# A change to a kernel

A Trainium2 kernel in raw Bass. Each change is traced through the code before it is run; then its result is given, and at the end why.

## The inputs

From the reference program:

~~~python
D_MODEL = 1024
BATCH = 1
SEQ = 128
DEPTH = 1
DEC_BATCH = 1
DEC_SEQ = 512
PAST_LEN = 128
GRID_W = 64
CONV_WIDTH = D_MODEL // 2
DN_HEADS = 4
DN_DK = (D_MODEL // 2) // DN_HEADS
DN_DV = (D_MODEL // 2) // DN_HEADS
DN_KEY = DN_HEADS * DN_DK
DN_VAL = DN_HEADS * DN_DV
CHUNK = 64
D_FF = 2816
N_MOD = 9
EPS = 1e-6
PROJ_DIM = 3 * CONV_WIDTH + 2 * DN_KEY + 2 * DN_VAL + 4 * DN_HEADS
SPLITS = [CONV_WIDTH, 2 * CONV_WIDTH, 3 * CONV_WIDTH,
          3 * CONV_WIDTH + 2 * DN_KEY + DN_VAL,
          3 * CONV_WIDTH + 2 * DN_KEY + 2 * DN_VAL]
kernel_name = "hybrid_conv_gdn_macaron_diffusion_step"
_drawn_inputs = setup_inputs
def setup_inputs(seed: int = 0) -> dict:
    key = jax.random.key(seed)
    ks = jax.random.split(key, 24)
    nrm = lambda k, shape, s: jax.random.normal(k, shape, jnp.float32) * s
    gain = lambda k, shape: 1.0 + 0.02 * jax.random.normal(k, shape, jnp.float32)
    dt = jnp.exp(jax.random.uniform(ks[15], (DEPTH, 2, DN_HEADS), jnp.float32,
                                    np.log(1e-3), np.log(1e-1)))
    return {
        "x_prompt": nrm(ks[0], (BATCH, SEQ, D_MODEL), 1.0),
        "x_sample": nrm(ks[1], (DEC_BATCH, DEC_SEQ, D_MODEL), 1.0),
        "state_dn_fwd": nrm(ks[2], (DEC_BATCH, DEPTH, DN_HEADS, DN_DK, DN_DV), 1.0),
        "state_dn_bwd": nrm(ks[3], (DEC_BATCH, DEPTH, DN_HEADS, DN_DK, DN_DV), 1.0),
        "c": nrm(ks[4], (DEC_BATCH, D_MODEL), 1.0),
        "c_ctx": nrm(ks[5], (D_MODEL,), 1.0),
        "w_ada": nrm(ks[6], (DEPTH, D_MODEL, N_MOD * D_MODEL), 0.5 * D_MODEL ** -0.5),
        "b_ada": nrm(ks[7], (DEPTH, N_MOD * D_MODEL), 0.02),
        "norm_ffn1": gain(ks[8], (DEPTH, D_MODEL)),
        "w_ffn1_in": nrm(ks[9], (DEPTH, D_MODEL, 2 * D_FF), D_MODEL ** -0.5),
        "w_ffn1_out": nrm(ks[10], (DEPTH, D_FF, D_MODEL), D_FF ** -0.5),
        "norm_mix": gain(ks[11], (DEPTH, D_MODEL)),
        "w_mix_in": nrm(ks[12], (DEPTH, D_MODEL, PROJ_DIM), D_MODEL ** -0.5),
        "conv_w": nrm(ks[13], (DEPTH, 3, CONV_WIDTH), 3 ** -0.5),
        "dn_conv_w": nrm(ks[14], (DEPTH, 3, 2 * DN_KEY + DN_VAL), 3 ** -0.5),
        "dn_a_log": jnp.log(jax.random.uniform(ks[16], (DEPTH, 2, DN_HEADS), jnp.float32, 1.0, 16.0)),
        "dn_dt_bias": dt + jnp.log(-jnp.expm1(-dt)),
        "dn_norm": gain(ks[17], (DEPTH, DN_DV)),
        "w_mix_out": nrm(ks[18], (DEPTH, CONV_WIDTH + DN_VAL, D_MODEL), (CONV_WIDTH + DN_VAL) ** -0.5),
        "norm_ffn2": gain(ks[19], (DEPTH, D_MODEL)),
        "w_ffn2_in": nrm(ks[20], (DEPTH, D_MODEL, 2 * D_FF), D_MODEL ** -0.5),
        "w_ffn2_out": nrm(ks[21], (DEPTH, D_FF, D_MODEL), D_FF ** -0.5),
        "norm_final": gain(ks[22], (D_MODEL,)),
    }
def setup_inputs(seed=0):
    import zlib
    import numpy as np
    out = dict(_drawn_inputs(seed))
    spreads = {}
    factors = {'state_dn_bwd': 2.887,
     'norm_ffn1': 8.0,
     'dn_norm': 64.0,
     'norm_ffn2': 21.738,
     'norm_final': 7.935}
    for name, (base, spread) in spreads.items():
        noise = np.random.default_rng([zlib.crc32(name.encode()), seed]).standard_normal(out[name].shape)
        drawn = base * np.exp(spread * noise) if base else spread * noise
        out[name] = __import__('jax').numpy.asarray(drawn.astype(out[name].dtype))
    for name, factor in factors.items():
        out[name] = (out[name] * factor).astype(out[name].dtype)
    return out
~~~

## The kernel

This version passes the check below. Parts that the changes do not touch are left out, as marked.

~~~python
from contextlib import ExitStack
import numpy as np
import concourse.bass as bass
from concourse import mybir
F32 = mybir.dt.float32
F32R = mybir.dt.float32r
BF16 = mybir.dt.bfloat16
ALU = mybir.AluOpType
ACT = mybir.ActivationFunctionType
P = 128
D = 1024
KD = D // P
TP, TS = 128, 512
T = TP + TS
TH = T // 2
NC = T // P
# ... lines 17 to 19 left out
HEADS = 4
CW = D // 2
# ... lines 22 to 25 left out
BS = 16
LEV0 = 4
LEVELS = 3
BPC = P // BS
GROUPS_DN = 2 * NC
HPL = BPC * (BS * P + BS)
PREP0 = 15
# ... lines 33 to 37 left out
U_MI = U_F1O + 3 * KD
U_MO = U_MI + 28
U_F2I = U_MO + KD
# ... lines 41 to 50 left out
C_ID, C_TRI, C_LEV, C_BLK = 0, P, 3 * P, 3 * P + 2 * LEVELS * P
C_NEG = C_BLK + P
C_SUB = C_NEG + 2 * P
NCONST = C_SUB + BS * BS
def constants():
# ... lines 56 to 58 left out
    for d in range(2):
        a, b = (j, i) if d == 0 else (i, j)
        out[:, C_TRI + d * P:C_TRI + (d + 1) * P] = a <= b
        for m in range(LEVELS):
            s = LEV0 + m
            joined = (a >> s) + 1 == (b >> s)
            c = C_LEV + (d * LEVELS + m) * P
            out[:, c:c + P] = -1.0 * (joined & ((b >> s) % 2 == 1))
        out[:, C_NEG + d * P:C_NEG + (d + 1) * P] = np.where(a <= b, 0.0, NEG)
    out[:, C_BLK:C_BLK + P] = j // BS == i // BS
    out[:, C_SUB:] = (np.eye(BS) - np.triu(np.ones((BS, BS)), 1)).reshape(1, -1)
    return out
def hybrid_layer(nc, x_prompt, x_sample, state_f, state_b, c, c_ctx, w_ada, b_ada, norm1, w1i, w1o, norm_mix,
                 w_mi, conv_w, dn_conv_w, a_log, dt_bias, dn_norm, w_mo, norm2, w2i, w2o, norm_f, consts,
                 y_prompt, y_sample, s_out_f, s_out_b):
    ctx = ExitStack()
    with ctx:
        sem = lambda name: ctx.enter_context(nc.semaphore(name))
        place = {"at": 16512}
        def sb(name, shape, dt, at=None):
            size = int(np.prod(shape[1:])) * (2 if dt == BF16 else 4)
            if at is None:
                at = place["at"]
                place["at"] += (size + 31) // 32 * 32
            return nc.alloc_sbuf_tensor_at(name, shape, dt, offset=at)
        x = sb("x", [P, KD, T], F32)
        at_h = place["at"]
        h_hi = sb("h_hi", [P, KD, T + 2], F32R)
        h_lo = sb("h_lo", [P, KD, T + 2], F32R)
        at_g = place["at"]
# ... lines 89 to 103 left out
        ident = sb("ident", [P, P], F32)
# ... lines 105 to 111 left out
        xin = sb("xin", [P, NC, D], F32, at=at_g)
        vrow = sb("vrow", [NROWS, P], F32, at=at_g + 20 * KB)
        brow = sb("brow", [9 * KD, P], F32, at=at_g + 20 * KB + 512)
        at_ada = at_g + (KF + 8) * 4 * T
# ... lines 116 to 119 left out
        assert at_ada + ADA * 8 * KB + 2048 + 1024 <= at_g + 2 * KF * 4 * T
        B = 4 * T
        qkv = sb("qkv", [P, 12, T], F32, at=at_g)
        zs = sb("zs", [P, 4, T], F32, at=at_g + 12 * B)
        yc = sb("yc", [P, 4, T], F32, at=at_g + 16 * B)
        ot = sb("ot", [P, HEADS, T], F32, at=at_g + 20 * B)
        wab = sb("wab", [P, KD, NAB], F32, at=at_g + 20 * B)
        wab_2 = sb("wab_2", [P, KD, 2, NAB], F32R, at=at_g + 20 * B + 512)
        abt = sb("abt", [2 * NAB, T + 2], F32, at=at_g + 20 * B + 1536)
        negf = sb("negf", [P, 2, P], F32, at=at_g + 22 * B)
        ktok = sb("ktok", [P, NC, CW], F32, at=at_g + 24 * B)
        vtok = sb("vtok", [P, NC, CW], F32, at=at_g + 28 * B)
        ss = sb("ss", [P, 4, T], F32, at=at_g + 36 * B)
        cc = sb("cc", [P, T], F32, at=at_g + 40 * B)
        uu = sb("uu", [P, T], F32, at=at_g + 41 * B)
        cv = sb("cv", [P, T], F32, at=at_g + 42 * B)
# ... lines 136 to 144 stand in the diff
            gsm[name] = sb("s_" + name, [P, 2, NC, HEADS], F32, at=off)
            off += 160
        off = at_g + 22 * B + 1024
        for name, width in (("ab", NC * NAB), ("adt", 16)):
            gsm[name] = sb(name, [P, width], F32, at=off)
            off += 4 * width
        spots = [at_g + 24 * B + 2048 * i for i in range(10)]
        per = lambda name: [sb(f"{name}{d}", [P, HEADS, P], F32, at=spots.pop(0)) for d in range(2)]
        DT = per("DT")
        gtri = DT
        Erow, LTp, QKp, qgp = per("Erow"), per("LTp"), per("QKp"), per("qgp")
        spots = [at_g + 20 * B + 2048 * i for i in range(2)]
# ... lines 157 to 163 stand in the diff
        kg, VN, VD, Sa, Sb, Sc = (per(n) for n in ("kg", "VN", "VD", "Sa", "Sb", "Sc"))
        keep = lambda name, n: nc.dram_tensor(name, [NC, 2, n], F32).ap()
        d_lt = keep("d_lt", HEADS * HPL)
        d_qk, d_qg, d_ke = keep("d_qk", P * CW), keep("d_qg", P * CW), keep("d_ke", P * CW)
        d_rt = nc.dram_tensor("d_rt", [NC, 2, 2, P * HEADS * BS], F32).ap()
# ... lines 169 to 175 stand in the diff
        yo_lo = sb("yo_lo", [P, 4, T], F32R, at=at_g + 28 * B)
        xg = sb("xg", [P, 2, T], F32, at=at_h + 2 * B)
        rfin = sb("rfin", [P, NC], F32, at=at_h + 5 * B)
        yo = sb("yo", [P, NC, D], F32, at=at_h + 8 * B)
        ps = [ctx.enter_context(nc.psum_tensor(f"ps{i}", [P, 512], F32)) for i in range(8)]
        acc = [[ps[2 * s][:, 0:TH], ps[2 * s + 1][:, 0:TH]] for s in (0, 1, 3)]
        accw = [[ps[2 * s][:, 0:TH], ps[2 * s + 1][:, 0:TH + 2]] for s in (0, 1, 3)]
# ... lines 183 to 186 left out
        in_x, in_vec, in_wab, in_adt, in_tri, in_lev = (sem(n) for n in (
            "in_x", "in_vec", "in_wab", "in_adt", "in_tri", "in_lev"))
# ... lines 189 to 210 left out
        cv_rdy, qs_rdy, q2_rdy, ssm, ss_rdy, st_rdy, qn_rdy = (sem(n) for n in (
            "cv_rdy", "qs_rdy", "q2_rdy", "ssm", "ss_rdy", "st_rdy", "qn_rdy"))
        cc_rdy, u_rdy, uc_rdy, y_rdy, z_rdy = (sem(n) for n in ("cc_rdy", "u_rdy", "uc_rdy", "y_rdy", "z_rdy"))
        wab_h, wab_rdy, ab_mm, ab_ev, ab_tr, ab_rdy = (sem(n) for n in (
            "wab_h", "wab_rdy", "ab_mm", "ab_ev", "ab_tr", "ab_rdy"))
        tok_tr, tok_evA, tok_evB = sem("tok_tr"), sem("tok_evA"), sem("tok_evB")
        act_g, dve_g, gsum, gates = sem("act_g"), sem("dve_g"), sem("gsum"), sem("gates")
        pair = lambda n: [sem(f"{n}{d}") for d in range(2)]
        gtri_rdy, row_rdy, erow_rdy, rowm, kk_rdy, dt_rdy, lt_rdy, qk_rdy = (pair(n) for n in (
            "gtri_rdy", "row_rdy", "erow_rdy", "rowm", "kk_rdy", "dt_rdy", "lt_rdy", "qk_rdy"))
        nt_rdy, x_mm, xm_rdy, tr_mm, t_rdy, rr_rdy = (pair(n) for n in (
            "nt_rdy", "x_mm", "xm_rdy", "tr_mm", "t_rdy", "rr_rdy"))
        in_rt = [pair("in_rt_even"), pair("in_rt_odd")]
        st_lt, st_qk, st_rt, in_lt, in_qk = (pair(n) for n in (
            "st_lt", "st_qk", "st_rt", "in_lt", "in_qk"))
# ... lines 226 to 244 left out
        def _(sp):
# ... lines 246 to 288 left out
            def prep_store(g):
                n, d = divmod(g, 2)
                sp.wait_ge(lt_rdy[d], n + 1)
                sp.dma_start(view(d_lt[n, d], [[P, P], [HPL, HEADS], [1, P]]), LTp[d][:, :, :]).then_inc(st_lt[d], 16)
                sp.wait_ge(qk_rdy[d], n + 1)
                sp.dma_start(view(d_qk[n, d], [[CW, P], [1, CW]]), QKp[d][:, :, :]).then_inc(st_qk[d], 16)
                if n > 0:
                    sp.wait_ge(qg_rdy[d], n)
                    sp.dma_start(view(d_qg[n, d], [[CW, P], [1, CW]]), qgp[d][:, :, :]).then_inc(st_qk[d], 16)
                    sp.dma_start(view(d_ke[n, d], [[CW, P], [1, CW]]), kep[d][:, :, :]).then_inc(st_qk[d], 16)
            def batch(b):
                return [(n, d, 64 * d + 32 * (n % 2)) for n in range(2 * b, min(2 * b + 2, NC)) for d in range(2)]
            def pack(b):
                if b > 0:
                    sp.wait_ge(solved, b)
                for n, d, p0 in batch(b):
                    sp.wait_ge(st_lt[d], 16 * (n + 1))
                    sp.dma_start(sub["u"][p0:p0 + 32, :, :], view(d_lt[n, d], [[BS * P + BS, 32], [P, BS], [1, BS]])
                                 ).then_inc(pk_in, 16)
            def unpack(b):
                sp.wait_ge(solved, b + 1)
                for n, d, p0 in batch(b):
                    for kind in range(2):
                        src = sub["x" if kind == d else "xt"]
                        sp.dma_start(view(d_rt[n, d, kind], [[BS * BS, 32], [1, BS * BS]]), src[p0:p0 + 32, :, :]
                                     ).then_inc(st_rt[d], 16)
            for n in range(28):
                col = strip_col(n)
                load_w(U_MI + n, n % 2, w_mi_v[:, :, col:col + P], KD)
                if n == 1:
                    sp.wait_ge(mm_done, U_MI)
                    sp.dma_start(wab[:, :, :], w_mi_v[:, :, AB0:AB0 + NAB]).then_inc(in_wab, 16)
                    sp.dma_start(tri[:, :, :], consts[:, C_TRI:C_TRI + 2 * P].rearrange("p (a b) -> p a b", a=2)
                                 ).then_inc(in_tri, 16)
                    sp.dma_start(negf[:, :, :], consts[:, C_NEG:C_NEG + 2 * P].rearrange("p (a b) -> p a b", a=2)
                                 ).then_inc(in_tri, 16)
                    sp.dma_start(sub["mask"][:, :, :], consts[:, C_SUB:C_SUB + BS * BS].rearrange(
                        "p (a b) -> p a b", a=BS)).then_inc(in_tri, 16)
# ... lines 327 to 330 left out
                g = n - PREP0 - 4
                if g >= 0:
                    prep_store(g)
                if g == 3:
                    pack(0)
                if g == 6:
# ... lines 337 to 363 stand in the diff
                        sp.wait_ge(w_mm[d], n - 1)
                    sp.wait_ge(st_lt[d], 16 * (n + 1))
                    sp.dma_start(LT[d][:, :, :], view(d_lt[n, d], [[P, P], [HPL, HEADS], [1, P]])
                                 ).then_inc(in_lt[d], 16)
                    if n > 0:
                        sp.wait_ge(st_qk[d], 16 * (3 * n + 1))
                        sp.dma_start(ke[d][:, :, :], view(d_ke[n, d], [[CW, P], [1, CW]])).then_inc(in_lt[d], 16)
            def dn_load_o(n):
                for d in range(2):
                    if n > 0:
                        sp.wait_ge(o_mm[d], n)
                    sp.wait_ge(st_qk[d], 16 * (3 * n + 1))
                    sp.dma_start(QK[d][:, :, :], view(d_qk[n, d], [[CW, P], [1, CW]])).then_inc(in_qk[d], 16)
                    if n > 0:
# ... lines 378 to 383 stand in the diff
            for n in range(1, NC):
                dn_load_t(n)
                if n == NC - 2:
                    unpack(2)
                dn_load_o(n)
            for j in range(2, KD):
                load_w(U_MO + j, j % 2, w_mo_v[:, :, P * j:P * j + P], KD)
# ... lines 391 to 401 left out
        def _(pe):
# ... lines 403 to 425 left out
            def spread(m):
                pe.wait_ge(r_rdy, 2 * m + 1)
                for t in range(NC):
                    last = pe.matmul(ps[4 + t // 4][:, t % 4 * P:t % 4 * P + P], rms[:, t:t + 1].to_broadcast([P, P]),
                                     ident[:, :], start=True, stop=True)
                last.then_inc(sum_mm, 1)
            pe.wait_ge(in_vec, 11 * 16)
            pe.transpose(ps[0][:, 0:NROWS], vrow[:, :], ident[0:NROWS, 0:NROWS])
            pe.transpose(ps[0][:, P:P + 9 * KD], brow[:, :], ident[0:9 * KD, 0:9 * KD]).then_inc(vec_tr, 1)
            pe.wait_ge(in_x, 16 * NC)
            for n in range(10):
                if n >= 2:
                    pe.wait_ge((x_evA, x_evB)[n % 2], n // 2)
                for m in range(4):
                    k, t = divmod(4 * n + m, NC)
                    last = pe.transpose(ps[2 + n % 2][:, m * P:m * P + P], xin[:, t, k * P:k * P + P], ident[:, :])
# ... lines 442 to 448 left out
            def ada_turn(n, blocks):
# ... lines 450 to 452 left out
                for b in range(blocks):
                    last = pe.transpose(adat[:, b * P:b * P + P], ada_r[:, b * P:b * P + P], ident[:, :])
# ... lines 455 to 518 left out
            def row(n, d):
                pe.wait_ge(gtri_rdy[d], n + 1)
                if n > 0:
                    pe.wait_ge(dt_rdy[d], n)
# ... lines 523 to 528 left out
            def products(n, d):
                t = chunk(n, d) * P
                if n == 0 and d == 0:
                    pe.wait_ge(qn_rdy, 4)
                else:
                    pe.wait_ge(lt_rdy[1 - d], n + d)
                    pe.wait_ge(qk_rdy[1 - d], n + d)
                for h in range(HEADS):
                    kt = qkv[:, 4 + h, t:t + P]
                    pe.matmul(hs(ps[6], h), kt, kt, start=True, stop=True)
                    last = pe.matmul(hs(ps[7], h), kt, qkv[:, h, t:t + P], start=True, stop=True)
# ... lines 540 to 546 left out
            for n in range(2, 28):
# ... lines 548 to 568 left out
                if n == 12:
                    pe.wait_ge(ab_ev, 1)
                    for t in range(NC):
                        for i in range(2):
                            last = pe.matmul(ps[6][:, t * NAB:(t + 1) * NAB], abt[:, t * P:t * P + P],
                                             ident[0:2 * NAB, i * NAB:(i + 1) * NAB], start=i == 0, stop=i == 1)
# ... lines 575 to 579 left out
                        gv = gsm["g"][:, d].rearrange("p c h -> p (c h)")
                        pe.matmul(ps[7][:, 32 * d:32 * d + 20], tri[:, d, :], gv, start=True, stop=True)
                        last = pe.matmul(ps[7][:, 64 + 32 * d:64 + 32 * d + 20], ones_t, gv, start=True, stop=True)
                    last.then_inc(gsum, 1)
                g = n - PREP0 - 1
                if 0 <= g < GROUPS_DN:
                    mask_row(*divmod(g, 2))
# ... lines 587 to 607 stand in the diff
                pe.wait_ge(t_rdy[d], 3 * n + m + 1)
                if n > 0 or m > 0:
                    pe.wait_ge(xm_rdy[d], 3 * n + m)
                nt = (NTa, NTb)[(3 * n + m) % 2][d]
                for h in range(HEADS):
                    last = pe.matmul(hs(bank[d][3], h), nt[:, h, :], Tm[d][:, h, :], start=True, stop=True)
                last.then_inc(x_mm[d], 1)
            def level_tr(n, d, m):
# ... lines 616 to 620 left out
                for h in range(HEADS):
                    if m < LEVELS - 1:
# ... lines 623 to 633 left out
            def v_product(n, d):
# ... lines 635 to 637 left out
                for h in range(HEADS):
                    rhs = VD[d][:, h, :] if n > 0 else hs(vtok[:, chunk(n, d), :], h)
# ... lines 640 to 664 left out
            def o_spread(i):
# ... lines 666 to 669 left out
                elif i == 2:
                    pe.wait_ge(o_read[1], NC)
                elif i > 2:
                    pe.wait_ge(on_rdy, i - 2)
                for h in range(HEADS):
                    last = pe.matmul(hs(ps[4 + i % 3], h), rc[:, HEADS * i + h:HEADS * i + h + 1].to_broadcast([P, P]),
                                     ident[:, :], start=True, stop=True)
# ... lines 677 to 682 stand in the diff
                if n == NC - 1:
                    for i in range(EARLY):
                        o_squares(i)
                if n < NC - 1:
                    for d in range(2):
                        level_x(n + 1, d, 0)
                if n >= 0:
                    for d in range(2):
                        if n < NC - 1:
                            s_product(n, d)
                        o_product(n, d, s_of(n, d))
                if n < NC - 1:
                    for m in range(LEVELS):
# ... lines 696 to 701 stand in the diff
                            for d in range(2):
                                w_product(n + 1, d, s_of(n + 1, d))
            def pair_tile(k, wait=None):
                if wait is not None:
                    pe.wait_ge(yl_rdy, wait)
                hi, lo = (yc_hi, yc_lo) if k < 4 else (yo_hi, yo_lo)
                for s in range(2):
# ... lines 709 to 715 left out
            def mix_out(j):
                s = j % 2
                pe.wait_ge(lo_ready, U_MO + j + 1)
# ... lines 719 to 726 left out
            pe.wait_ge(lo_ready, U_MO + 2)
# ... lines 728 to 754 left out
            def turn_y(j):
# ... lines 756 to 758 left out
                for t in range(NC):
                    last = pe.transpose(ps[6 + t // 4][:, t % 4 * P:t % 4 * P + P], xg[:, j % 2, t * P:t * P + P],
                                        ident[:, :])
# ... lines 762 to 769 left out
        def _(act):
            def split_hi(u, slot, kt, u_half, first=False):
                act.wait_ge(w_in[slot], 16 * u_half + 16)
                if not first:
                    act.wait_ge(mm_done, u - 1)
                nc.scalar.activation(w_hi[:, slot, 0:kt * P], w_raw[:, slot, 0:kt * P], ACT.Copy
                                     ).then_inc(hi_ready, 1)
# ... lines 777 to 786 left out
            act.dma_start(ident[:, :], consts[:, C_ID:C_ID + P]).then_inc(in_vec, 16)
            act.wait_ge(vec_tr, 1)
            nc.scalar.activation(vec[:, :], ps[0][:, 0:NROWS], ACT.Copy).then_inc(vec_rdy, 1)
            nc.scalar.activation(bada[:, :], ps[0][:, P:P + 9 * KD], ACT.Copy).then_inc(vec_rdy, 1)
# ... lines 791 to 795 left out
            for n in range(0, 10, 2):
                act.wait_ge(x_tr, n + 1)
                nc.scalar.activation(xf[:, n * 512:n * 512 + 512], ps[2][:, :], ACT.Copy).then_inc(x_evA, 1)
# ... lines 799 to 803 left out
            def ada_out(n, width):
# ... lines 805 to 807 left out
                nc.scalar.activation(ada_r[:, 0:width], adap[:, 0:width], ACT.Copy).then_inc(ada_row, 1)
# ... lines 809 to 815 left out
            def spread_out(m):
                act.wait_ge(sum_mm, 2 * m + 2)
                nc.scalar.activation(rinv[:, 0:4 * P], ps[4][:, :], ACT.Copy)
                nc.scalar.activation(rinv[:, 4 * P:T], ps[5][:, 0:P], ACT.Copy).then_inc(r_rdy, 1)
# ... lines 820 to 826 left out
            for u in range(2):
                split_hi(u, u, KD, 0, first=True)
# ... lines 829 to 837 left out
            def swiglu_in(i, u0, a0, i0):
                if not (isinstance(i, int) and i == 0):
                    split_hi(u0 + 2 * i + 1, 1, KD, u0 // 2 + i)
                split_hi(u0 + 2 * i + 2, 0, KD, u0 // 2 + i + 1)
# ... lines 842 to 852 left out
            def split_out(u0, q):
                k0, k1 = KO[q % 3] if q < 3 * KD else (0, KD)
                split_hi(u0 + q, q % 2, k1 - k0, (u0 + q) // 2)
# ... lines 856 to 868 left out
            split_hi(U_MI + 1, 1, KD, (U_MI + 1) // 2)
# ... lines 870 to 873 left out
            def split_mix(n):
                u = U_MI + n + 2
                if n < 26:
                    split_hi(u, n % 2, KD, u // 2)
# ... lines 878 to 881 left out
            for n in range(28):
                evicted = (acc_free[n % 2], A_MI // 2 + n // 2 + 1)
                if n == 8:
                    act.wait_ge(in_wab, 16)
                    nc.scalar.activation(wab_2[:, :, 0, :], wab[:, :, :], ACT.Copy).then_inc(wab_h, 1)
# ... lines 887 to 899 left out
                g = n - PREP0 - 1
                if 2 <= g < GROUPS_DN:
                    m, d = divmod(g, 2)
# ... lines 903 to 907 left out
                if 0 <= g < GROUPS_DN:
                    m, d = divmod(g, 2)
# ... lines 910 to 913 left out
                    last.then_inc(dt_rdy[d], 1)
                if 4 <= n <= 7:
                    act.wait_ge(ssm, n - 3)
                    for b in range(2):
                        last = nc.scalar.activation(ss[:, n - 4, PART[b]], sums[b], ACT.Copy)
                    last.then_inc(ss_rdy, 1)
                split_mix(n)
                if n < 12:
# ... lines 922 to 931 left out
                    nc.scalar.activation(qkv[:, tile, :], cv[:, :], ACT.Silu).then_inc(qs_rdy, 1)
                    if n < 4:
                        act.wait_ge(qs_rdy, n + 1)
                        nc.scalar.activation(ss[:, n, :], qkv[:, tile, :], ACT.Square).then_inc(q2_rdy, 1)
# ... lines 936 to 946 left out
                    act.wait_ge(ss_rdy, 4)
                    for k in range(4):
                        nc.scalar.activation(ss[:, k, :], ss[:, k, :], ACT.Sqrt, bias=eps[:, :]).then_inc(st_rdy, 1)
            def tok(t):
                act.wait_ge(tok_tr, 2 * t + 1)
                if t == 0:
# ... lines 953 to 963 stand in the diff
                    for m in range(LEVELS):
                        for d in range(2):
                            act.wait_ge(x_mm[d], 3 * (n + 1) + m + 1)
# ... lines 967 to 972 stand in the diff
                                             ).then_inc(oq_rdy, 1)
                    for d, out in enumerate((s_out_f, s_out_b)):
                        act.wait_ge(s_rdy[d], 1)
                        act.dma_start(out[0, 0].rearrange("h k v -> k h v"), Sb[d][:, :, :]).then_inc(st_done, 16)
            def o_square(i):
                c0 = ODONE[i]
                if i >= 3:
                    act.wait_ge(osum, i - 2)
                nc.scalar.activation(osq[i % 3][:, :, :], ot[:, :, c0 * P:c0 * P + P], ACT.Square).then_inc(osq_rdy, 1)
            def o_root(i0, i1):
                act.wait_ge(osum, i1)
                nc.scalar.activation(rc[:, HEADS * i0:HEADS * i1], ps[7][:, HEADS * i0:HEADS * i1], ACT.Sqrt,
                                     bias=eps_o[:, :], scale=1.0 / P).then_inc(ort_rdy, 1)
            for d in range(2):
                act.wait_ge(o_read[d], NC - 1)
                act.wait_ge(st_rt[d], 32 * NC)
            for i in range(EARLY):
                o_square(i)
            act.wait_ge(y_rdy, 4)
            for k in range(4):
                nc.scalar.activation(yc_hi[:, k, :], yc[:, k, :], ACT.Copy).then_inc(yh_rdy, 1)
# ... lines 994 to 1000 left out
            for i in range(NC):
                c0 = ODONE[i]
                act.wait_ge(on_rdy, i + 1)
                nc.scalar.activation(yo_hi[:, :, c0 * P:c0 * P + P], ot[:, :, c0 * P:c0 * P + P], ACT.Copy
# ... lines 1005 to 1009 left out
            for j in range(1, KD):
                u = U_MO + j + 1
                split_hi(u, u % 2, KD, u // 2)
                after_mix(j - 1)
            split_hi(U_F2I + 1, 1, KD, (U_F2I + 1) // 2)
            after_mix(KD - 1)
            root(2)
            split_hi(U_F2I + 2, 0, KD, U_F2I // 2 + 1)
# ... lines 1018 to 1026 left out
            def copy_y(j):
                act.wait_ge(y_tr, j + 1)
                nc.scalar.activation(yo[:, 0:4, j * P:j * P + P], ps[6][:, :].rearrange("p (t f) -> p t f", t=4), ACT.Copy)
                nc.scalar.activation(yo[:, 4, j * P:j * P + P], ps[7][:, 0:P], ACT.Copy).then_inc(y_ev, 1)
# ... lines 1031 to 1042 left out
            for t in range(1, NC, 2):
                nc.scalar.activation(yo[:, t, :], yo[:, t, :], ACT.Copy, scale=rfin[:, t:t + 1]).then_inc(y_ev, 1)
        @block.vector
        def _(dve):
            link = seq(dve)
            def split_lo(u, slot, kt):
                dve.wait_ge(hi_ready, u + 1)
                nc.vector.tensor_tensor(w_lo[:, slot, 0:kt * P], w_raw[:, slot, 0:kt * P],
                                        w_hi[:, slot, 0:kt * P].bitcast(F32), ALU.subtract).then_inc(lo_ready, 1)
# ... lines 1052 to 1106 left out
            for u in range(2):
                split_lo(u, u, KD)
# ... lines 1109 to 1121 left out
            def swiglu_in(i, u0, a0, i0, a_slot=0):
                if not (isinstance(i, int) and i == 0):
                    split_lo(u0 + 2 * i + 1, 1, KD)
                dve.wait_ge(mm_done, u0 + 2 * i + 1)
                scaled(sa, a_slot, 0)
                split_lo(u0 + 2 * i + 2, 0, KD)
# ... lines 1128 to 1170 left out
            def split_out(u0, q):
                k0, k1 = KO[q % 3] if q < 3 * KD else (0, KD)
                split_lo(u0 + q, q % 2, k1 - k0)
# ... lines 1174 to 1186 left out
            split_lo(U_MI + 1, 1, KD)
# ... lines 1188 to 1239 left out
            def prepare(n, d):
                dve.wait_ge(kk_rdy[d], n + 1)
                dve.wait_ge(dt_rdy[d], n + 1)
# ... lines 1243 to 1249 left out
                last.then_inc(lt_rdy[d], 1)
                nc.vector.tensor_tensor(flat(QKp[d]), ps[7][:, :], flat(DT[d]), ALU.mult).then_inc(qk_rdy[d], 1)
            def sub_start(b):
                dve.wait_ge(pk_in, (64, 128, 160)[b])
                if b == 0:
                    dve.wait_ge(in_tri, 48)
                else:
                    dve.wait_ge(st_rt[0], 64 * b)
                    dve.wait_ge(st_rt[1], 64 * b)
                u, neg, xs, mask = (sub[n] for n in ("u", "n", "x", "mask"))
                half = P // 2
                nc.vector.tensor_tensor(neg[0:half, :, :], u[0:half, :, :], mask[0:half, :, :], ALU.mult)
                nc.vector.tensor_tensor(neg[half:P, :, :], u[half:P, :, :].rearrange("p a b -> p b a"),
                                        mask[half:P, :, :], ALU.mult)
                link(nc.vector.tensor_scalar(xs[:, :, :], mask[:, :, :], 0.0, None, ALU.max))
            def sub_rows(j1, j0):
                neg, xs, tmp = (sub[n] for n in ("n", "x", "tmp"))
                for j in range(j1, j0 - 1, -1):
                    w = BS - 1 - j
                    link(nc.vector.tensor_tensor(
                        tmp[:, 0:w, 0:w], neg[:, j:j + 1, j + 1:BS].to_broadcast([P, w, w]),
                        xs[:, j + 1:BS, j + 1:BS].rearrange("p k i -> p i k"), ALU.mult))
                    link(nc.vector.tensor_reduce(xs[:, j, j + 1:BS], tmp[:, 0:w, 0:w], mybir.AxisListType.X, ALU.add))
# ... lines 1273 to 1276 left out
            for n in range(28):
# ... lines 1278 to 1280 left out
                                            ).then_inc(wab_rdy, 1)
                if n == 10:
                    dve.wait_ge(in_tri, 48)
                    nc.vector.tensor_copy(negb[:, :, :], negf[:, :, :])
                    link(nc.vector.tensor_copy(identb[:, :], ident[:, :]))
                if n == 13:
# ... lines 1287 to 1292 stand in the diff
                    dve.wait_ge(ab_mm, 1)
                    for b in range(2):
                        last = nc.vector.tensor_tensor(abt[:, PARTW[b]], ps[4 + b][0:2 * NAB, 0:TH + 2 * b],
                                                       rinv[0:2 * NAB, PARTW[b]], ALU.mult)
                    link(last)
                    for g, t0, t1 in GROUPS:
# ... lines 1299 to 1307 left out
                elif n % 3 == 1:
                    dve.wait_ge(y_rdy, (n - 16) // 3)
# ... lines 1310 to 1312 left out
                if n < 26:
                    split_lo(U_MI + n + 2, n % 2, KD)
# ... lines 1315 to 1334 left out
                elif n % 3 == 0:
                    m = (n - 16) // 3
                    dve.wait_ge(acc_free[n % 2], A_MI // 2 + n // 2 + 1)
                    shifted(yc[:, m, :], cv).then_inc(y_rdy, 1)
                if 12 <= n < 16:
                    k = n - 12
                    dve.wait_ge(st_rdy, k + 1)
                    link(nc.vector.reciprocal(ss[:, k, :], ss[:, k, :]))
                    nc.vector.tensor_tensor(qkv[:, 4 + k, :], qkv[:, 4 + k, :], ss[:, k, :], ALU.mult
                                            ).then_inc(qn_rdy, 1)
                if n == 13:
                    gates_second()
                if n == PREP0 + 7:
# ... lines 1348 to 1366 stand in the diff
            def o_add(i):
                c0 = ODONE[i]
                dve.wait_ge(osq_rdy, i + 1)
                if i == 0:
                    dve.wait_ge(oq_rdy, HEADS)
                nc.vector.tensor_tensor(osq[i % 3][:, :, :], osq[i % 3][:, :, :], qkv[:, 0:4, c0 * P:c0 * P + P], ALU.add
                                        ).then_inc(oq_rdy, 1)
            for n in range(-1, NC):
                if n >= 0:
# ... lines 1376 to 1382 left out
                    if n == NC - 1:
# ... lines 1384 to 1390 left out
                        nc.vector.reciprocal(rc[:, 0:HEADS * EARLY], rc[:, 0:HEADS * EARLY]).then_inc(orr_rdy, 1)
                    for d in range(2):
# ... lines 1393 to 1408 left out
                            nc.vector.tensor_copy(dst, b3(bank[d][2])).then_inc(o_read[d], 1)
                        else:
                            if c0 == 0:
                                dve.wait_ge(o_read[0], 1)
                            else:
                                dve.wait_ge(o_read[1 - d], (NC - c0 if d == 0 else c0) + 1)
# ... lines 1415 to 1420 stand in the diff
                                nc.vector.tensor_tensor(flat(Tm[d]), flat(Tm[d]), bank[d][0][:, :], ALU.add
                                                        ).then_inc(t_rdy[d], 1)
                            R = Rm[(n + 1) % 2][d]
                            dve.wait_ge(rr_rdy[d], 4 * (n + 1) + m + 1)
                            nc.vector.tensor_tensor(flat(R), flat(R), bank[d][2][:, :], ALU.add).then_inc(rr_rdy[d], 1)
                        if m == 1 and n >= 0:
                            for d in range(2):
                                c0 = chunk(n + 1, d)
                                dve.wait_ge(w_mm[d], n + 1)
                                if n > 0:
                                    dve.wait_ge(v_mm[d], n + 1)
# ... lines 1432 to 1437 stand in the diff
                            sub_rows(BS - 2 - 3 * i, BS - 4 - 3 * i)
                        if i == 5:
                            sub_end()
            def o_low(i):
                c0 = ODONE[i]
                dve.wait_ge(yh_rdy, 4 + i + 1)
                nc.vector.tensor_tensor(yo_lo[:, :, c0 * P:c0 * P + P], ot[:, :, c0 * P:c0 * P + P],
# ... lines 1445 to 1464 left out
            nc.vector.reciprocal(rc[:, HEADS * EARLY:], rc[:, HEADS * EARLY:]).then_inc(orr_rdy, 1)
# ... lines 1466 to 1474 left out
            for j in range(KD):
                u = U_MO + j + 1
                if j > 0:
                    split_lo(u, u % 2, KD)
                    after_mix(j - 1)
                residual(1, j, U_MO + j + 1, j % 2, KD + j)
                if j == 0:
                    shift_columns(2)
            split_lo(U_F2I + 1, 1, KD)
            after_mix(KD - 1)
            invert(2)
            split_lo(U_F2I + 2, 0, KD)
# ... lines 1487 to 1504 left out
        def _(pool):
# ... lines 1506 to 1510 left out
            def decayed_qk(n, d):
                c0 = chunk(n, d)
                pool.wait_ge(erow_rdy[d], n)
                pool.wait_ge(qn_rdy, 4)
                if n > 1:
                    pool.wait_ge(st_qk[d], 16 * (3 * n - 2))
                nc.gpsimd.tensor_tensor(qgp[d][:, :, :], qkv[:, 0:4, c0 * P:c0 * P + P], Erow[d][:, :, :], ALU.mult)
                nc.gpsimd.tensor_tensor(kep[d][:, :, :], qkv[:, 4:8, c0 * P:c0 * P + P], Erow[d][:, :, :], ALU.mult
                                        ).then_inc(qg_rdy[d], 1)
            for g in range(GROUPS_DN + 1):
                n, d = divmod(g, 2)
                if g < GROUPS_DN:
                    if n > 0:
                        pool.wait_ge(lt_rdy[d], n)
                        pool.wait_ge(qk_rdy[d], n)
                    nc.gpsimd.tensor_tensor(gtri[d][:, :, :], rep(tri[:, d, :]), bc(G["g"], d, chunk(n, d)), ALU.mult
                                            ).then_inc(gtri_rdy[d], 1)
                if g > 2:
                    decayed_qk(*divmod(g - 1, 2))
            pool.wait_ge(z_rdy, 4)
            nc.gpsimd.tensor_tensor(zs[:, :, :], zs[:, :, :], vec[:, R_DNN:R_DNN + 1].rearrange(
# ... lines 1532 to 1537 stand in the diff
                return nc.gpsimd.tensor_tensor(dst[:, :, :].rearrange("p h (b c) -> p h b c", c=BS),
                                               src.to_broadcast([P, HEADS, BPC, BS]), blk4, ALU.mult)
            def mask(n, d, m):
                i = 3 * n + m
                if m == 0:
                    pool.wait_ge(in_lt[d], 16 * (2 * n + 1))
                if i > 1:
                    pool.wait_ge(x_mm[d], i - 1)
                nc.gpsimd.tensor_tensor((NTa, NTb)[i % 2][d][:, :, :], LT[d][:, :, :],
                                        rep(lev[:, LEVELS * d + m, :]), ALU.mult).then_inc(nt_rdy[d], 1)
            for n in range(NC):
                for d in range(2):
                    pool.wait_ge(in_rt[n % 2][d], 32 * (n // 2 + 1))
                    if n > 0:
                        pool.wait_ge(x_mm[d], 3 * n)
                    expand(Tm[d], n, d, 1).then_inc(t_rdy[d], 1)
                    mask(n, d, 0)
                for d in range(2):
                    if n > 0:
                        pool.wait_ge(rr_rdy[d], 4 * n)
                    if n > 1:
# ... lines 1559 to 1568 stand in the diff
                        if n > 0:
                            pool.wait_ge(s_mm[d], n)
                        nc.gpsimd.tensor_tensor(kg[d][:, :, :], kt, bc(G["kgs"], d, chunk(n, d)), ALU.mult
                                                ).then_inc(kg_rdy[d], 1)
            pool.wait_ge(o_read[0], NC - 1)
            pool.wait_ge(o_read[1], NC - 1)
            for i in range(EARLY):
# ... lines 1576 to 1582 left out
def kernel(**inputs):
# ... lines 1584 to 1587 left out
    for name in _INS:
        a = np.ascontiguousarray(inputs[name])
        arrays[f"in_{name}"] = a
        args.append(nc.dram_tensor(f"in_{name}", a.shape, mybir.dt.from_np(a.dtype), kind="ExternalInput").ap())
    arrays["in_consts"] = constants()
    args.append(nc.dram_tensor("in_consts", (P, NCONST), F32, kind="ExternalInput").ap())
    for i, shape in enumerate(_OUTS):
        args.append(nc.dram_tensor(f"out_{i}", shape, F32, kind="ExternalOutput").ap())
# ... lines 1596 to 1598 left out
~~~

## The check

Each version is built for the chip and then run in the instruction-level simulator with its race detector on. The run must end, and the outputs must be finite and agree with the reference within bounds. A version can fail by a data race, a semaphore race, a deadlock, NaN or inf, wrong values, a read of memory that it has not written, or a refusal by the build. The simulator fills memory that was never written with NaN and refuses most reads of bytes that still belong to an earlier tile. The race detector takes semaphore waits and drains, with what follows from them, as order. Queue order serves between TensorE's matmuls and transposes, except in the row-tile case below; on another engine it does not order a compute instruction's write after an earlier compute instruction's read, whatever the distance. It also counts as data races, when nothing orders them, two engines on one PSUM bank and 32-partition quadrant, reads included; two matmuls from different row tiles of one tiling mode into one bank and quadrant; and two Pool instructions in which different Q7 cores both read or both write the same 16 partitions, the cores being counted from each operand's start partition. A wait on an engine's compute instruction covers its earlier compute instructions. Most reads of SBUF or PSUM bytes last written under another tensor's name are refused, padding included.

## Change 1, to the kernel above

~~~diff
--- before.py
+++ after.py
@@ -136,9 +136,9 @@
         tri = sb("tri", [P, 2, P], F32, at=at_g + 43 * B)
         negb = sb("negb", [P, 2, P], BF16, at=at_g + 43 * B + 1024)
         identb = sb("identb", [P, P], BF16, at=at_g + 43 * B + 1536)
-        lev = sb("lev", [P, 2 * LEVELS, P], F32, at=at_g + 40 * B)
-        blk = sb("blk", [P, P], F32, at=at_g + 40 * B + 3072)
-        rt16 = [sb(f"rt16_{d}", [P, 2, 2, HEADS * BS], F32, at=at_g + 40 * B + 3584 + 1024 * d) for d in range(2)]
+        lev = sb("lev", [P, 2 * LEVELS, P], F32, at=at_g + 36 * B)
+        blk = sb("blk", [P, P], F32, at=at_g + 36 * B + 3072)
+        rt16 = [sb(f"rt16_{d}", [P, 2, 2, HEADS * BS], F32, at=at_g + 36 * B + 3584 + 1024 * d) for d in range(2)]
         gsm = {}
         off = at_sa
         for name in ("g", "beta", "gc", "ngc", "gt", "gl", "kgs", "t1", "t2", "t3"):
@@ -157,7 +157,7 @@
         kep = per("kep")
         sub = {name: sb("sub_" + name, [P, BS, BS], F32, at=at_g + 32 * B + 1024 * i)
                for i, name in enumerate(("u", "n", "x", "xt", "tmp", "mask"))}
-        spots = [at_h + 2048 * i for i in range(20)] + [at_g + 36 * B + 2048 * i for i in range(5)] + \
+        spots = [at_h + 2048 * i for i in range(20)] + [at_g + 40 * B + 2048 * i for i in range(5)] + \
                 [at_g + 32 * B + 6144 + 2048 * i for i in range(2)] + [at_g + 8 * B + 2048 * i for i in range(5)]
         NTa, NTb, Tm, QK, qg, Xm, LT, ke = (per(n) for n in ("NTa", "NTb", "Tm", "QK", "qg", "Xm", "LT", "ke"))
         Rm = [per("Rm0_"), per("Rm1_")]
@@ -169,7 +169,7 @@
         def view(t, dims):
             return bass.AP(tensor=t.tensor, offset=t.offset, ap=dims)
         osq = [sb(f"osq{i}", [P, HEADS, P], F32, at=at_g + 32 * B + 2048 * i) for i in range(3)]
-        rc = sb("rc", [P, NC * HEADS], F32, at=at_g + 40 * B + 5632)
+        rc = sb("rc", [P, NC * HEADS], F32, at=at_g + 36 * B + 5632)
         yc_hi = sb("yc_hi", [P, 4, T], F32R, at=at_g + 4 * B)
         yo_hi = sb("yo_hi", [P, 4, T], F32R, at=at_g + 8 * B)
         yc_lo = sb("yc_lo", [P, 4, T], F32R, at=at_g + 24 * B)
@@ -337,27 +337,31 @@
                     unpack(0)
                 if g == 7:
                     pack(1)
+                if n == 18:
+                    sp.wait_ge(qn_rdy, 4)
+                    sp.dma_start(lev[:, :, :], consts[:, C_LEV:C_LEV + 2 * LEVELS * P].rearrange("p (a b) -> p a b", b=P)
+                                 ).then_inc(in_lev, 16)
+                    sp.dma_start(blk[:, :], consts[:, C_BLK:C_BLK + P]).then_inc(in_lev, 16)
             prep_store(9)
             w_mo_v = w_mo[0].rearrange("(k p) f -> p k f", p=P)
             for j in range(2):
                 load_w(U_MO + j, j % 2, w_mo_v[:, :, P * j:P * j + P], KD)
-            unpack(1)
-            pack(2)
-            sp.wait_ge(y_rdy, 4)
-            sp.dma_start(lev[:, :, :], consts[:, C_LEV:C_LEV + 2 * LEVELS * P].rearrange("p (a b) -> p a b", b=P)
-                         ).then_inc(in_lev, 16)
-            sp.dma_start(blk[:, :], consts[:, C_BLK:C_BLK + P]).then_inc(in_lev, 16)
+            def load_rt(n, d):
+                sp.wait_ge(st_rt[d], 32 * (n + 1))
+                for kind in range(2):
+                    sp.dma_start(rt16[d][:, n % 2, kind, :].rearrange("p (h c) -> p h c", h=HEADS),
+                                 view(d_rt[n, d, kind], [[BS, P], [P * BS, HEADS], [1, BS]])
+                                 ).then_inc(in_rt[n % 2][d], 16)
+            for d in range(2):
+                load_rt(0, d)
             sp.wait_ge(mm_done, U_MO)
             def dn_load_t(n):
                 for d in range(2):
                     if n > 1:
                         sp.wait_ge(t_rdy[d], 3 * (n - 2) + 1)
                         sp.wait_ge(rr_rdy[d], 4 * (n - 2) + 1)
-                    sp.wait_ge(st_rt[d], 32 * (n + 1))
-                    for kind in range(2):
-                        sp.dma_start(rt16[d][:, n % 2, kind, :].rearrange("p (h c) -> p h c", h=HEADS),
-                                     view(d_rt[n, d, kind], [[BS, P], [P * BS, HEADS], [1, BS]])
-                                     ).then_inc(in_rt[n % 2][d], 16)
+                    if n > 0:
+                        load_rt(n, d)
                     if n > 0:
                         sp.wait_ge(nt_rdy[d], 3 * n)
                     if n > 1:
@@ -378,6 +382,8 @@
                         sp.dma_start(qg[d][:, :, :], view(d_qg[n, d], [[CW, P], [1, CW]])).then_inc(in_qk[d], 16)
             dn_load_t(0)
             dn_load_o(0)
+            unpack(1)
+            pack(2)
             sp.wait_ge(tok_tr, 10)
             for d, state in enumerate((state_f, state_b)):
                 sp.dma_start(Sc[d][:, :, :], state[0, 0].rearrange("h k v -> k h v")).then_inc(in_s[d], 16)
@@ -587,21 +593,25 @@
                     products(*divmod(g, 2))
                 if 0 <= g + 1 < GROUPS_DN:
                     row(*divmod(g + 1, 2))
-            for n in range(10):
-                t, isv = divmod(n, 2)
-                if n == 0:
+            def tokens(t):
+                if t == 0:
                     pe.wait_ge(qs_rdy, 12)
-                if n < 2:
                     acc_wait(A_MO // 2, 0)
-                else:
-                    pe.wait_ge((tok_evA, tok_evB)[n % 2], n // 2)
-                for h in range(HEADS):
-                    last = pe.transpose(ps[n % 2][:, h * P:h * P + P],
-                                        qkv[:, (8 if isv else 4) + h, t * P:t * P + P], ident[:, :])
-                last.then_inc(tok_tr, 1)
+                    for d in range(2):
+                        pe.wait_ge(dt_rdy[d], NC)
+                for isv in range(2):
+                    if t > 0:
+                        pe.wait_ge((tok_evA, tok_evB)[isv], t)
+                    for h in range(HEADS):
+                        last = pe.transpose(ps[1 + 4 * isv][:, h * P:h * P + P],
+                                            qkv[:, (8 if isv else 4) + h, t * P:t * P + P], ident[:, :])
+                    last.then_inc(tok_tr, 1)
+            tokens(0)
+            tokens(1)
             acc_wait(A_MO // 2, 1)
-            pe.wait_ge(tok_evA, 5)
-            pe.wait_ge(tok_evB, 5)
+            for d in range(2):
+                pe.wait_ge(lt_rdy[d], NC)
+                pe.wait_ge(qk_rdy[d], NC)
             bank = [[ps[4 * d + i] for i in range(4)] for d in range(2)]
             def level_x(n, d, m):
                 pe.wait_ge(nt_rdy[d], 3 * n + m + 1)
@@ -677,6 +687,9 @@
                 last.then_inc(ob_mm, 1)
             s_of = lambda n, d: {0: None, 1: Sc[d], 2: Sa[d], 3: Sc[d], 4: Sa[d]}[n]
             for n in range(-1, NC):
+                if n == 0:
+                    pe.wait_ge(tok_evA, NC)
+                    pe.wait_ge(tok_evB, NC)
                 if n >= 0:
                     for d in range(2):
                         v_product(n, d)
@@ -696,6 +709,8 @@
                         for d in range(2):
                             if m > 0:
                                 level_x(n + 1, d, m)
+                        if n < 0:
+                            tokens(2 + m)
                         for d in range(2):
                             level_tr(n + 1, d, m)
                         if m == 1 and n >= 0:
@@ -953,11 +968,9 @@
                     for d in range(2):
                         act.wait_ge(st_lt[d], 16 * NC)
                         act.wait_ge(st_qk[d], 16 * (3 * NC - 2))
-                nc.scalar.activation(ktok[:, t, :], ps[0][:, :], ACT.Copy).then_inc(tok_evA, 1)
-            for t in range(NC):
-                tok(t)
-            for j in range(2):
-                split_hi(U_MO + j, j, KD, U_MO // 2)
+                nc.scalar.activation(ktok[:, t, :], ps[1][:, :], ACT.Copy).then_inc(tok_evA, 1)
+            tok(0)
+            tok(1)
             bank = [[ps[4 * d + i] for i in range(4)] for d in range(2)]
             for n in range(-1, NC):
                 if n < NC - 1:
@@ -967,6 +980,10 @@
                             if 3 * (n + 1) + m > 0:
                                 act.wait_ge(tr_mm[d], 3 * (n + 1) + m)
                             nc.scalar.activation(flat(Xm[d]), bank[d][3][:, :], ACT.Copy).then_inc(xm_rdy[d], 1)
+                        if n < 0:
+                            tok(2 + m)
+                        if n == 0 and m < 2:
+                            split_hi(U_MO + m, m, KD, U_MO // 2)
                 if n == 0:
                     for h in range(HEADS):
                         nc.scalar.activation(qkv[:, h, :], qkv[:, h, :], ACT.Square, scale=P * EPS ** 0.5
@@ -1287,6 +1304,9 @@
                     gates_first()
                 if 0 <= n - PREP0 - 2 < GROUPS_DN:
                     prepare(*divmod(n - PREP0 - 2, 2))
+                if n == PREP0 + 11:
+                    sub_start(1)
+                    sub_rows(BS - 2, 5)
                 if n == 15:
                     gates_third()
                 if n == 12:
@@ -1348,19 +1368,18 @@
                     sub_start(0)
                     sub_rows(BS - 2, 0)
                     sub_end()
-                if n == PREP0 + 10:
-                    sub_start(1)
-                    sub_rows(BS - 2, 0)
+                if n == PREP0 + 11:
+                    sub_rows(4, 0)
                     sub_end()
-            for t in range(NC):
+            def tok(t):
                 dve.wait_ge(tok_tr, 2 * t + 2)
                 if t == 0:
                     for d in range(2):
                         dve.wait_ge(st_lt[d], 16 * NC)
                         dve.wait_ge(st_qk[d], 16 * (3 * NC - 2))
-                nc.vector.tensor_copy(vtok[:, t, :], ps[1][:, :]).then_inc(tok_evB, 1)
-            for j in range(2):
-                split_lo(U_MO + j, j, KD)
+                nc.vector.tensor_copy(vtok[:, t, :], ps[5][:, :]).then_inc(tok_evB, 1)
+            tok(0)
+            tok(1)
             bank = [[ps[4 * d + i] for i in range(4)] for d in range(2)]
             b3 = lambda t: t[:, :].rearrange("p (h j) -> p h j", h=HEADS)
             s_of = lambda n, d: {0: None, 1: Sc[d], 2: Sa[d], 3: Sc[d], 4: Sa[d]}[n]
@@ -1415,6 +1434,8 @@
                             nc.vector.tensor_tensor(dst, dst, b3(bank[d][2]), ALU.add).then_inc(o_read[d], 1)
                 if n < NC - 1:
                     for m in range(LEVELS):
+                        if n < 0:
+                            tok(2 + m)
                         for d in range(2):
                             dve.wait_ge(tr_mm[d], 3 * (n + 1) + m + 1)
                             if m < LEVELS - 1:
@@ -1432,6 +1453,8 @@
                                 nc.vector.tensor_tensor(flat(VD[d]), vtok[:, c0, :], bank[d][1][:, :], ALU.subtract
                                                         ).then_inc(wt_rdy[d], 1)
                         i = 3 * n + m
+                        if 0 <= i < 2:
+                            split_lo(U_MO + i, i, KD)
                         if i == 0:
                             sub_start(2)
                         if 0 <= i < 5:
@@ -1532,6 +1555,7 @@
                 "p (a b) -> p a b", a=1).to_broadcast([P, HEADS, T]), ALU.mult).then_inc(oz_rdy, 1)
             pool.wait_ge(in_lev, 32)
             pool.wait_ge(mm_done, U_MO)
+            pool.wait_ge(tok_tr, 1)
             blk4 = blk[:, :].rearrange("p (a b c) -> p a b c", a=1, b=BPC).to_broadcast([P, HEADS, BPC, BS])
             def expand(dst, n, d, kind):
                 src = rt16[d][:, n % 2, kind, :].rearrange("p (h a c) -> p h a c", h=HEADS, a=1)
@@ -1559,10 +1583,11 @@
                         pool.wait_ge(v_mm[d], n - 1)
                     expand(Rm[n % 2][d], n, d, 0).then_inc(rr_rdy[d], 1)
                     mask(n, d, 1)
+                for d in range(2):
+                    mask(n, d, 2)
                 if n == 0:
                     pool.wait_ge(tok_evA, NC)
-                for d in range(2):
-                    mask(n, d, 2)
+                    pool.wait_ge(y_rdy, 4)
                 for d in range(2):
                     kt = ktok[:, chunk(n, d), :].rearrange("p (h j) -> p h j", h=HEADS)
                     if n < NC - 1:
~~~

### Trace

1. Hunks in order.
- `lev`, `blk`, `rt16` move from `at_g + 40 * B` to `36 * B`. The five-entry `spots` run moves the other way, and `rc` goes to `36 * B + 5632`.
- SP: `lev`/`blk` are loaded at n == 18 after `qn_rdy` 4. `load_rt(0, d)` comes early. `unpack(1)`/`pack(2)` follow `dn_load_o(0)`.
- PE: `tokens(t)` uses `ps[1]`/`ps[5]`. Two trips precede the levels and three lie inside n = -1.
- ACT/DVE: `tok(t)` is spread the same way, and U_MO splits move to n = 0. DVE `sub_start(1)` moves to n == 26.
- Pool: new `tok_tr` 1 and `y_rdy` 4 waits; `mask(n, d, 2)` precedes the `tok_evA` wait.

2. Layout. B = 2560. `ss` fills 36B to 40B (10240 bytes). `lev` is 3072, `blk` 512 and `rt16` 2048, which ends at 5632; `rc` adds 80. They do not overlap. Taking `per` in pairs, spots 20 to 24 are kg0, kg1, VN0, VN1, VD0 at 40B + 0, 2048, 4096, 6144, 8192. They now cover `cc`, `uu`, `cv` (to 7680), `tri` (to 8704), `negb` (to 9216) and `identb` (to 9472). Five slots end at 10240 = 44B, so the old extent is kept.

3. Is `ss` dead when `lev` lands? Its last use is `qkv[:, 4 + k, :], ss[:, k, :]`, incrementing `qn_rdy`, at DVE n = 12..15. SP waits for 4 at n == 18. The ACT Sqrt precedes through `st_rdy`, the PE sums through `ssm`. DVE n = 15 needs strips only up to U_MI+17, already issued by SP, so no cycle arises. `rt16` is issued later on SP after the same wait.

4. Can kg hit live `cc`/`uu`/`cv`? Pool waits `tok_evA` 5 and `y_rdy` 4 first. `y_rdy` 4 is the DVE `shifted` at n = 27; the wait covers earlier DVE reads. `tok_evA` covers every ACT instruction of the 28-strip loop. Closed on both engines.

5. VN and VD0 over `cv`, `tri`, `negb`, `identb`. The VN writer's lines are left out, but VN is the result of `v_product`, before which PE now has `pe.wait_ge(tok_evB, NC)`. That increment follows DVE's `cv` reads. `tri` is read by Pool into `gtri`; PE waits `gtri_rdy` in `row`. PE reads `tri` at n == 14 and the mask rows end at n = 25, all ahead in its queue. VD0 is written after `w_mm`, later still. The order follows.

6. PSUM for tokens. `ps[1]` belongs to accumulator slot 0, and `acc_wait(A_MO // 2, 0)` precedes. `ps[5]` last served the row work of d = 1, which ACT reads into DT; `dt_rdy[d]` NC is waited for both d. `tokens(t)` for t > 0 waits `tok_evA` t before `ps[1]` and `tok_evB` t before `ps[5]`. The readers are ACT on `ps[1]` and DVE on `ps[5]`, one engine each.

7. PSUM for the levels. `level_x` writes `ps[3]` and `ps[7]`: slot 1 is waited, and `qk_rdy` 5 frees `ps[7]`. Banks 0 and 2 of each d are `ps[0]`, `ps[2]`, `ps[4]`, `ps[6]`, covered by slots 0 and 1, `dt_rdy` and `lt_rdy` 5. Bank 1 holds tokens during n = -1; its users `v_product`, `w_product` and `s_product` start at n = 0 behind both `tok_ev` waits. Two engines do not meet on a bank, which the Trainium skill's PSUM page calls a hardware error.

8. Interleaving by hand. PE: tokens(0), tokens(1), level_x(0,d,0), tokens(2), level_tr(0,d,0). ACT: tok(0), tok(1), Xm copies, tok(2). DVE: tok(0), tok(1), tok(2), then `tr_mm` 1. tokens(2) needs both counts at 2, which both engines give without any level. At m = 1, level_x needs `t_rdy` from DVE's m = 0 step, after tok(2); tokens(3) needs 3, already given. At m = 2 tokens(4) needs 4 in the same way. No cycle.

9. Pool at n = 0: mask 2 needs `x_mm` 1 only and stands before `tok_evA` 5. tokens(4) follows level_x m = 2, which needs mask 2. The new order closes that cycle.

10. SP: `unpack(1)` waits `solved` 2. DVE solves batch 1 at n = 26, `sub_start(1)` waiting `pk_in` 128 and `st_rt` 64. `pack(1)` runs at SP n = 26, needing groups up to 7 (DVE n = 24). `unpack(0)` is at SP n = 25. `tok_tr` 10 needs `load_rt(0)`, LT(0) and the levels of n = -1; all stand before it. `sub_start(2)` needs `st_rt` 128 and `pk_in` 160, issued before Sc loads. Closed.

11. Is `st_rt[d]` 32 unambiguous in `load_rt(0)`? `unpack(0)` puts four increments of 16 on each `st_rt[d]`, for n = 0 and n = 1. Formerly `unpack(1)` ran first: its `solved` 2 implied DVE's `st_rt` 64, so 32 was settled. Now SP waits before it. `prep_store(9)` waits `lt_rdy[1]` 5, from `prepare(9)` at DVE n = 26, which stands just ahead of `sub_start(1)`. `load_w` lines are left out. So DVE's wait no longer settles whether 32 could be met by n = 1's stores. The DMA page of the Trainium skill warns against one semaphore for two transfers in flight.

12. How does the check take it? At n = 2 the unchanged wait is 96, with n = 2 and n = 3 stores from `unpack(1)` both issued. SP has by then waited only `t_rdy` 1, `nt_rdy` 3 and `o_mm` 1; `sub_start(2)`, the first wait on 128, lies behind level_tr(1), after `o_product(0)`. That version passed with this wait. The new 32 is a like wait, and between the stores and the wait lie `pack(1)`, two strip loads and `prep_store(9)`, so in time the data has landed. This stays the doubt, not a certain fault.

13. U_MO splits: ACT at n = 0, m = 0 and 1; DVE at i = 0 and 1 waits `hi_ready`. Counts keep the order U_MO, U_MO+1. `w_in` was issued before the levels, `mm_done` U_MO is met, and PE uses `lo_ready` U_MO+2 only afterwards. Closed.

14. The split solver: `sub_rows(14, 5)` then `sub_rows(4, 0)` in n = 26 covers j = 14..0 once. The buffers at 32B are untouched by the strip work between.

15. Pool's first Tm/NT writes lie over `h_hi`/`h_lo`, whose matmul reads end by `mm_done` U_MO; `tok_tr` 1 covers PE further. `ktok`/`vtok` still wait `st_lt` 80 and `st_qk` 208 before covering DT to qgp.

16. Weighing: no certain fault. A semaphore race on `st_rt` 32 ranks first among possible ones, a data race on `d_rt` behind it. The riskiest new overlay is kg over `cc`/`uu`, closed by `pool.wait_ge(y_rdy, 4)` with `tok_evA` NC. The forecast is a pass with that doubt.

Verdict before the run: it passes the check (chance of passing: 68 in 100).

### Result

The version passed the check. It also gave the right result on a Trainium2 chip.

## Why change 1 passed

A near version deadlocked:

~~~text
DeadlockException: Deadlock detected!
simulate(): machine quiescent with 8 timeline(s) still parked — deadlock:
  Core 0: PE waits for PL, PL waits for PE.
  The program has branches, so an instruction said to be still to come may never run.
  Core 0: PE is stuck at I-4843 (EventSemaphore, just before kernel.py:623): t_rdy0 (Sem196) is 5 and must be >= 6. PL I-10362 (TensorTensor, kernel.py:1562) would add 1, but PL is stuck at it; 9 more instructions would add to it.
[cut]
~~~

From that version to this one:

~~~diff
--- before.py
+++ after.py
@@ -983,7 +983,7 @@
                         if n < 0:
                             tok(2 + m)
+                        if n == 0 and m < 2:
+                            split_hi(U_MO + m, m, KD, U_MO // 2)
                 if n == 0:
-                    for j in range(2):
-                        split_hi(U_MO + j, j, KD, U_MO // 2)
                     for h in range(HEADS):
                         nc.scalar.activation(qkv[:, h, :], qkv[:, h, :], ACT.Square, scale=P * EPS ** 0.5
@@ -1454,7 +1454,7 @@
                                                         ).then_inc(wt_rdy[d], 1)
                         i = 3 * n + m
+                        if 0 <= i < 2:
+                            split_lo(U_MO + i, i, KD)
                         if i == 0:
-                            for j in range(2):
-                                split_lo(U_MO + j, j, KD)
                             sub_start(2)
                         if 0 <= i < 5:
~~~

The easiest break was where the `U_MO` splits went. They now run among the level steps, where ACT, DVE and PE wait on one another.

In the near version DVE ran both `split_lo` at `i == 0`, while ACT ran both `split_hi` after its copies for all three levels at n = 0. The message has PE at `t_rdy0` 5, needing 6: the wait of `level_x(1, 0, 2)`. Five is three adds for n = 0, Pool's `expand` and DVE's m = 0 add. By the code the sixth is DVE's m = 1 add, behind `split_lo`, which waits `hi_ready`. ACT was likely at `x_mm[0]` 6, which PE's stuck matmuls give. The message names only the PE and PL pair; PL is likely at the n = 2 `expand`, which waits `x_mm[d]` 6 too. The DVE and ACT part is read from the code, since the output is cut.

Here `if n == 0 and m < 2:` puts each `split_hi` right after that level's copies, and `if 0 <= i < 2:` takes one `split_lo` per level. ACT's m = 0 copies need `x_mm` 4, hence `t_rdy` 4, Pool's add. Its m = 1 copies need `t_rdy` 5, added before DVE's first split. The rule, from the code: a split's producer must not stand behind work that needs its consumer's later adds.

The trace in hindsight. The forecast was right, but step 13, the deciding place, closed on counts (`hi_ready`, `w_in`, `mm_done`) and did not run the splits against the levels of n = 0. Steps 8 and 9 did this soundly for the tokens and mask 2.

Step 12 is false twice. "waited only `t_rdy` 1, `nt_rdy` 3 and `o_mm` 1": SP had also waited `solved` 2, `tok_tr` 10 and `rr_rdy` 1, among others. "two strip loads and prep_store(9)": after `unpack(0)` come four `load_w` calls and prep_store 7, 8 and 9.

Step 12's landing of the data was a guess; step 6's reader of `ps[5]` rests on left-out lines. The pass settles, for the check, the `st_rt` 32 doubt of step 11 and the kg overlay.

To carry over. When work with a producer on one engine and a consumer on another is moved into a loop whose steps those engines hand each other, run one trip and check that the producer stands before any wait that needs the consumer's later increments.
